# A change to a kernel

A Trainium2 kernel in raw Bass. Each change is traced through the code before it is run; then its result is given, and at the end why.

## The inputs

From the reference program:

~~~python
D_MODEL = 1024
BATCH = 1
SEQ = 1024
DEPTH = 1
DEC_BATCH = 1
DEC_SEQ = 1024
PAST_LEN = 128
GRID_W = 64
D_ATTN = D_MODEL // 2
HEAD_DIM = 64
N_Q_HEADS = D_ATTN // HEAD_DIM
N_KV_HEADS = 2
Q_PER_KV = N_Q_HEADS // N_KV_HEADS
KV_WIDTH = N_KV_HEADS * HEAD_DIM
Q_BLOCK = 128
ROPE_THETA = 10000.0
ROPE_SECTION = HEAD_DIM // 2
QK_EPS = 1e-6
D_LRU = D_MODEL - D_ATTN
N_LRU_HEADS = 8
LRU_HEAD_DIM = D_LRU // N_LRU_HEADS
CONV_WIDTH = 4
CONV_LEFT = CONV_WIDTH // 2
LRU_C = 8.0
D_MIX = D_ATTN + D_LRU
D_IN_PROJ = D_ATTN + 2 * KV_WIDTH + 2 * D_LRU
N_GROUPS = 4
EXPERTS_PER_GROUP = 4
N_EXPERTS = N_GROUPS * EXPERTS_PER_GROUP
TOP_K = 2
D_EXPERT = 256
LN_EPS = 1e-5
DEEPNORM_ALPHA = (2.0 * DEPTH) ** 0.25
DEEPNORM_BETA = (8.0 * DEPTH) ** -0.25
kernel_name = 'hymba_rglru_axial_gqa_hmoe_encoder'
~~~

The reference program's inputs, by name, type and shape:

~~~text
x_prompt: float32 [1, 1024, 1024]
x_sample: float32 [1, 1024, 1024]
ln_in_g: float32 [1024]
ln_in_b: float32 [1024]
w_in: float32 [1, 1024, 1792]
conv_w: float32 [1, 4, 512]
conv_b: float32 [1, 512]
lru_wa: float32 [1, 2, 8, 64, 64]
lru_ba: float32 [1, 2, 8, 64]
lru_wx: float32 [1, 2, 8, 64, 64]
lru_bx: float32 [1, 2, 8, 64]
lru_lambda: float32 [1, 2, 512]
q_norm_g: float32 [1, 64]
k_norm_g: float32 [1, 64]
attn_out_g: float32 [1, 512]
lru_out_g: float32 [1, 512]
w_out: float32 [1, 1024, 1024]
ln1_g: float32 [1, 1024]
ln1_b: float32 [1, 1024]
router_wg: float32 [1, 1024, 4]
router_bg: float32 [1, 4]
router_we: float32 [1, 1024, 4, 4]
router_be: float32 [1, 4, 4]
exp_w1: float32 [1, 16, 1024, 256]
exp_w3: float32 [1, 16, 1024, 256]
exp_w2: float32 [1, 16, 256, 1024]
ln2_g: float32 [1, 1024]
ln2_b: float32 [1, 1024]
~~~

## The kernel

This version passes the check below. Parts that the changes do not touch are left out, as marked.

~~~python
# ... lines 1 to 4 stand in the diff
F32 = mybir.dt.float32
BF16 = mybir.dt.bfloat16
F16 = mybir.dt.float16
F32R = mybir.dt.float32r
I32 = mybir.dt.int32
U32 = mybir.dt.uint32
ALU = mybir.AluOpType
ACT = mybir.ActivationFunctionType
AX = mybir.AxisListType.X
P = 128
D = 1024
# ... lines 16 to 18 left out
T = SEQS * SEQ
NT = T // P
# ... lines 21 to 38 left out
NE = G * E_IN_G
DE = 256
# ... lines 41 to 45 left out
MT = 2 * NT + NE
SLOTS = MT * P
LN_EPS = 1e-5
QK_EPS = 1e-6
LRU_C = 8.0
ALPHA = 2.0 ** 0.25
# ... lines 52 to 54 left out
class Chain:
    def __init__(self, eng, sem, done=0):
        self.eng, self.sem, self.done, self.n = eng, sem, done, 0
    def __call__(self, ins):
        self.n += 1
        ins.then_inc(self.sem, 1)
        self.eng.wait_ge(self.sem, self.done + self.n)
def rsqrt(dve, link, x, y, t, wide=False):
    rsqrt_guess(dve, link, x, y, t)
    rsqrt_steps(dve, link, x, y, t, wide)
# ... lines 65 to 68 left out
def rsqrt_steps(dve, link, x, y, t, wide=False):
    for _ in range(NEWTON):
        if x.shape[-1] == 1 and not wide:
# ... lines 72 to 82 left out
def build(nc, x, ln_in_g, ln_in_b, w_in, conv_w, conv_b, lru_wa, lru_ba, lru_wx, lru_bx, lru_lambda,
# ... lines 84 to 90 left out
    sum_dram = nc.dram_tensor("sum_dram", (T + P, D), F32, kind="Internal").ap()
# ... lines 92 to 94 left out
    with ExitStack() as whole, ExitStack() as to_routing:
        sb = lambda n, s, d=F32: whole.enter_context(nc.sbuf_tensor(n, s, d))
        of_stage, give_back = whole.enter_context(semaphores(nc))
# ... lines 98 to 100 left out
        with ExitStack() as kept:
# ... lines 102 to 153 left out
            late = lambda n, s: to_routing.enter_context(nc.sbuf_tensor("l_" + n, s, F32, side="right"))
            s_last = late("s_tile1", [P, DW])
            h1 = late("h1_tile", [P, D])
            gain, shift = late("ln1_g_b", [P, D]), late("ln1_b_b", [P, D])
            mv, rr = late("mv1", [P, 2]), late("rstds", [P, 2])
            last_shift = late("last_shift", [P, 1])
            h1_stored = sem("h1_stored")
            attend(nc, sem, lambda: (give_back('a_'), give_back('b_')), q_t, q_in, w_out, out_g, wo_hi_early, wo_lo_early, ln1_g, ln1_b, router_bg, router_be, r_w, w_r, ident, k_hi, k_lo, v_all, lru_dram, lru_sums, h_dram, q_dram, h1_dram, sum_dram,
                   logits, s_last, h1, gain, shift, mv, rr, last_shift, h1_stored)
        sb = lambda n, s, d=F32: whole.enter_context(nc.sbuf_tensor(n, s, d))
# ... lines 164 to 169 left out
        with ExitStack() as kept:
# ... lines 171 to 176 left out
            with ExitStack() as room:
# ... lines 178 to 181 left out
                tiles, hot_tile = r("tiles", [P, MT, 2 * NT], F16), r("hot_tile", [P, MT, 2 * NT], F16)
# ... lines 183 to 196 left out
        def sem(name):
            own.append(nc.alloc_semaphore(prefix + name))
            return own[-1]
# ... lines 200 to 208 left out
def project_xy(nc, sem, y_stored, x, ln_g, ln_b, w_in, ident, identr, xc_dram, y_dram, k_hi, k_lo, v_all, wq_raw, wq_hi, raw, wq_lo,
               spare, h_dram, ht_hi_dram, ht_lo_dram, lru_vectors, lru_rows, quarter_decay, nhalf_decay,
               router, r_w, w_r, ln_rows):
    with ExitStack() as ctx:
        sb = lambda n, s, d=F32: ctx.enter_context(nc.sbuf_tensor(n, s, d))
        ps = lambda n, s, d=F32: ctx.enter_context(nc.psum_tensor(n, s, d))
        NF = 2 * FT
        NB = 4
        BW = NF * P // NB
# ... lines 218 to 220 left out
        g_b, b_b = ln_rows
# ... lines 222 to 235 left out
        def small(*shape):
# ... lines 237 to 241 left out
        stats = small(2, 12)
        mv = small(2, 2)
        ln1_cols = small(2, KD)
        var, tmp, rstd, shift = [small(2) for n in range(4)]
# ... lines 246 to 254 left out
        x_in = [sem(f"x_tile_loaded{j}") for j in range(2)]
        dve_link = sem("dve_link_a")
        stats_done = sem("stats_done")
        xn_done = sem("normalised")
# ... lines 259 to 281 left out
        def _(sp):
            w_rows = w_in[0].rearrange("(k p) n -> p k n", p=P)[:, :, QKVW:QKVW + NF * P]
            def load_tile(t):
                sp.dma_start(xt[t % 2], x[t * P:(t + 1) * P, :]).then_inc(x_in[t % 2], 16)
            for t in range(2):
                load_tile(t)
            for b in range(NB):
                if b == 0:
                    sp.dma_start(g_b[:], row(ln_g, D)).then_inc(ln_sem, 16)
                    sp.dma_start(b_b[:], row(ln_b, D)).then_inc(ln_sem, 16)
# ... lines 292 to 323 left out
        def _(pe):
# ... lines 325 to 333 left out
            def project(c, f):
# ... lines 335 to 341 left out
                cols = slice(f * P, (f + 1) * P)
# ... lines 343 to 353 left out
        def _(act):
            def split(b):
                cols = slice(b * BW, (b + 1) * BW)
                act.wait_ge(w_in_sem[b], 16)
                act.activation(w_hi[:, :, cols], raw[:, :, cols], ACT.Copy).then_inc(hi_made, 1)
            def normalise(c):
                act.wait_ge(stats_done, c)
                for j in range(2):
                    act.activation(xt[j], xt[j], ACT.Identity, bias=shift[:, j:j + 1], scale=rstd[:, j:j + 1])\
                       .then_inc(xn_done, 1)
# ... lines 364 to 374 left out
            def store_turned(c):
                u = c % 2
                tiles = lambda dram: dram[2 * c:2 * c + 2].rearrange("j p n -> p j n")
                halves = lambda v: v[:, u, :].bitcast(F32).rearrange("p (j n) -> p j n", j=2)
                act.wait_ge(hi_done, 2 * c + 2)
                act.dma_start(tiles(ht_hi_dram), halves(k_hi)).then_inc(t_stored[u], 16)
                act.wait_ge(lo_done, 2 * c + 2)
                act.dma_start(tiles(ht_lo_dram), halves(k_lo)).then_inc(t_stored[u], 16)
# ... lines 383 to 461 left out
        def _(dve):
# ... lines 463 to 465 left out
            def split(f):
                cols = slice(f * P, (f + 1) * P)
# ... lines 468 to 470 left out
            def norms(c):
                for j in range(2):
                    dve.wait_ge(x_in[j], 16 * c + 16)
# ... lines 474 to 479 left out
                if c >= 2:
                    dve.wait_ge(xn_done, 2 * c - 2)
                link(dve.tensor_scalar(var[:], mv[:, :, 1], LN_EPS, None, ALU.add))
                rsqrt(dve, link, var[:], rstd[:], tmp[:])
                if c:
                    dve.scalar_tensor_tensor(shift[:], mv[:, :, 0], -1.0, rstd[:], ALU.mult, ALU.mult)\
                       .then_inc(stats_done, 1)
            def whole_norm():
                dve.wait_ge(ln_sem, 32)
                for t in range(2):
                    dve.scalar_tensor_tensor(ht[t], xt[t], mv[:, t, 0:1], g_b[:], ALU.subtract, ALU.mult).then_inc(hg_done, 1)
                    dve.wait_ge(hg_done, t + 1)
                    dve.scalar_tensor_tensor(ht[t], ht[t], rstd[:, t:t + 1], b_b[:], ALU.mult, ALU.add).then_inc(h_done, 1)
            def gain(c):
                for j in range(2):
                    t = 2 * c + j
                    dve.wait_ge(xn_done, t - 1)
                    dve.wait_ge(h_stored[j], 16 * c)
                    dve.wait_ge(tr_done, t - 1)
                    dve.tensor_tensor(ht[j], xt[j], g_b[:], ALU.mult).then_inc(hg_done, 1)
# ... lines 500 to 598 left out
def qkv_lru(nc, sem, clear_old, xy_stored, raw, w_hi, w_lo, spare, q_g, k_g, rope, ident, identr, ht_hi_dram, ht_lo_dram, k_hi, k_lo, v_all, q_dram,
            lru_wa, lru_wx, xc_dram, y_dram, lru_dram, gb, quarter_decay, nhalf_decay, lru_sums, w_out, r_w, w_r, h_dram,
            small_rooms, q_ahead, q_in, gains, out_g, wo_hi, wo_lo):
    with ExitStack() as ctx:
        sb = lambda n, s, d=F32: ctx.enter_context(nc.sbuf_tensor(n, s, d))
        ps = lambda n, s, d=F32: ctx.enter_context(nc.psum_tensor(n, s, d))
        SUMS = 800
        UNITS = [(s, f) for s in range(SEQS) for f in range(FT)]
        NU = len(UNITS)
        TILES = [NT - 1, NT - 2] + list(range(NT - 2))
        turned_last = lambda t: [v[:, 1, :].rearrange("p (j k n) -> p j k n", j=2, k=KD)[:, t % 2] for v in (k_hi, k_lo)]
        GROUPS = [[0]] + [[2 * g - 1, 2 * g] for g in range(1, NU)] + [[NT - 1]]
        NG = 4
        GH = 2 * NG
        hr, k_st, g_b, (ss, ms, tmp, rs) = small_rooms
# ... lines 614 to 675 left out
        x_in = [sem(f"lru_x_loaded{j}") for j in range(2)]
# ... lines 677 to 682 left out
        root_done = sem("root_done")
# ... lines 684 to 703 left out
        def _(sp):
# ... lines 705 to 728 left out
            rows = w_out[0].rearrange("(k p) n -> p k n", p=P)
# ... lines 730 to 785 left out
        def _(pe):
            def sums(n, out, first=SUMS):
                pe.wait_ge(ones_made, 1)
                pe.wait_ge(squared, n + 1)
                for c in range(TPS):
                    last = pe.matmul(out[:, first + c:first + c + 1], r[n % 2][:, 1, c * P:(c + 1) * P], ones[:, 0:1],
                                     start=True, stop=True)
                return last
# ... lines 794 to 891 left out
        def _(act):
# ... lines 893 to 911 left out
            def split(t):
# ... lines 913 to 916 left out
                rows = by_head(rt[u])
# ... lines 918 to 927 left out
            def evict_k(t):
# ... lines 929 to 932 left out
                cols = slice(TILES[t] * P, (TILES[t] + 1) * P)
# ... lines 934 to 952 left out
            def gate_tanhs(n, pair):
# ... lines 954 to 962 left out
                for b in (2 * pair, 2 * pair + 1):
                    act.wait_ge(gates_done, GH * n + b + 1)
                    act.activation(dst[:, d, b % 2 * 512:(b % 2 + 1) * 512], gp[b % 2][:], ACT.Tanh,
                                   bias=gb[:, 2 * d + of_input, f:f + 1], scale=0.5).then_inc(sig_done, 1)
            def decays(n):
# ... lines 968 to 976 left out
                for d in range(2):
                    nhalf = nhalf_decay[:, d, f:f + 1]
                    act.activation(a[:, d], a[:, d], ACT.Exp, bias=nhalf, scale=nhalf).then_inc(da_done, 1)
            def root(n):
# ... lines 981 to 1128 left out
        def _(pool):
# ... lines 1130 to 1136 left out
            for kind in range(2):
                gain = g_b[:, kind:kind + 1, :]
# ... lines 1139 to 1159 left out
            def split(t):
                u = t % 2
                rows = by_head(rt[u])
# ... lines 1163 to 1175 left out
def attend(nc, sem, clear_old, q_t, q_in, w_out, out_g, w_hi_early, w_lo_early, ln_g, ln_b, router_bg, router_be, r_w, w_r, ident,
           k_hi, k_lo, v_all, lru_dram, lru_sums, h_dram, q_dram, h1_dram, sum_dram, logits,
           s_last, h1, g_b, b_b, mv, rr, last_shift, h1_stored):
    with ExitStack() as ctx:
        sb = lambda n, s, d=F32: ctx.enter_context(nc.sbuf_tensor("d_" + n, s, d))
        ps = lambda n, s, d=F32: ctx.enter_context(nc.psum_tensor("d_" + n, s, d))
# ... lines 1182 to 1194 left out
        var = sb("vars", [P, 2])
# ... lines 1196 to 1220 left out
        tmp = sb("tmp_a", [P, 2])
        hb = sb("h_tile", [P, DW])
        stats = sb("stats1", [P, 12])
# ... lines 1224 to 1261 left out
        stats_done = sem("ln1_half_stats_done")
        ln_done = sem("ln1_stats_done")
        xn_done = sem("ln1_normalised")
# ... lines 1265 to 1509 left out
        def _(dve):
            dve.memset(ones[:], 1.0).then_inc(ones_made, 1)
            dve.memset(var[:], 1.0).then_inc(ones_made, 1)
# ... lines 1513 to 1560 left out
            def add_parts(t, u, i):
# ... lines 1562 to 1566 left out
                dve.reciprocal(rinv[:, pair], rsum[:, u, pair]).then_inc(rinv_done, 1)
# ... lines 1568 to 1580 left out
            def half_stats(t, half):
                dve.nop(nofuse=True)
                dve.bn_stats(stats[:, 6 * half:6 * half + 6], s_t[t][:, 512 * half:512 * half + 512]).then_inc(stats_done, 1)
            def norm_start(link, t, post, late):
                if late:
                    dve.wait_ge(stats_done, 2 * (t - 1))
# ... lines 1587 to 1592 left out
                if late:
                    dve.wait_ge(xn_done, t - 1)
                some = slice(0 if post else 1, 2)
                rsqrt_guess(dve, link, var[:, some], rr[:, some], tmp[:, some])
            def norm_end(link, t, post, late):
                some = slice(0 if post else 1, 2)
                rsqrt_steps(dve, link, var[:, some], rr[:, some], tmp[:, some], wide=True)
                if late:
                    dve.tensor_scalar(shift1[:], mv[:, 0:1], rr[:, 1:2], -1.0, ALU.mult, ALU.mult).then_inc(ln_done, 1)
# ... lines 1602 to 1620 left out
            def aux(t, u, h, post, late):
# ... lines 1622 to 1646 left out
                if h == 5 and late:
                    dve.wait_ge(ln_done, t - 1)
# ... lines 1649 to 1669 left out
            dve.wait_ge(ln_done, t - 1)
# ... lines 1671 to 1676 left out
            for cut in range(3):
                dve.wait_ge(attn_proj, cut + 1)
                add_attn(0, cut, last_out[3 + cut]).then_inc(sum_made, 1)
                if cut:
# ... lines 1681 to 1683 left out
                    dve.bn_stats(stats[:, 6 * half:6 * half + 6], s[:, halves[half]]).then_inc(last_stats, 1)
            dve.wait_ge(last_stats, 2)
            dve.nop(nofuse=True)
            dve.wait_ge(xn_done, t)
# ... lines 1688 to 1693 left out
        def _(pool):
            def affine(t, u):
                pool.wait_ge(xn_done, t + 2)
                pool.wait_ge(h1_stored, 32 * t + 32)
                for half in range(2):
                    part = slice(half * 512, (half + 1) * 512)
                    pool.tensor_tensor(h1[:, part], s_t[u][:, part], g_b[:, part], ALU.mult).then_inc(hg_done, 1)
# ... lines 1701 to 1717 left out
def route(nc, sem, logits, lists, tile_expert, split_next, before_last, last_tile, h1_dram, sum_dram,
          exp_w1, exp_w3, exp_w2, up_w, down_w, last_rows, h1_stored, ix, xg, gathered, room, banks,
          w_in, up_hi_made, down_hi_made, tables_done, while_listed, sb):
    lanes, hot_lane, tiles, hot_tile, picked = room
# ... lines 1722 to 1742 left out
    both = sb("both", [P, NT, NE], BF16)
# ... lines 1744 to 1800 left out
    spread = sem("numbers_spread")
# ... lines 1802 to 1804 left out
    rows, g_b, b_b, row_shift, rr = last_rows
    rows_normal = sem("last_rows_normalised")
    def on_pool(pool):
        link = Chain(pool, pool_link)
# ... lines 1809 to 1813 left out
        link(pool.affine_select(out=tri_f[:], in_=tri_f[:], compare_op=ALU.is_gt, fill=-1.0, base=0,
                                pattern=[[1, P]], channel_multiplier=-1))
# ... lines 1816 to 1832 left out
        pool.tensor_tensor(rows[:, 0:D], rows[:, 0:D], b_b[:], ALU.add).then_inc(last_h1, 2)
# ... lines 1834 to 1841 left out
        pool.wait_ge(h1_stored, 32 * NT + 32)
# ... lines 1843 to 1849 left out
    def on_sp(sp):
        load_expert(sp, exp_w1, exp_w3, exp_w2, up_w[0], down_w[0], 0, 0, w_in[0])
        sp.wait_ge(last_h1, 2)
        for dst in (h1_dram, sum_dram):
            sp.dma_start(dst[T - P:T, 0:D], last_rows[0][:, 0:D]).then_inc(h1_stored, 16)
        load_expert(sp, exp_w1, exp_w3, exp_w2, up_w[0], down_w[0], 1, 1, w_in[1])
    def on_act(act):
        act.activation(rows[:, 0:D], rows[:, 0:D], ACT.Identity, bias=row_shift[:], scale=rr[:, 1:2]).then_inc(rows_normal, 1)
# ... lines 1858 to 1860 left out
        act.activation(lanes[:], lane_f[:].unsqueeze(2).broadcast_to([P, P, PAIRS]), ACT.Copy).then_inc(spread, 1)
        act.wait_ge(gap_done, 1)
        act.activation(x2[:], gap[:], ACT.Exp).then_inc(x2_done, 1)
        act.activation(tiles[:], tile_f[:].unsqueeze(2).broadcast_to([P, MT, PAIRS]), ACT.Copy).then_inc(spread, 1)
# ... lines 1865 to 1870 left out
    def on_dve(dve):
        link = Chain(dve, dve_link)
# ... lines 1873 to 1903 left out
        dve.reciprocal(m2[:], m1[:]).then_inc(weights_ready, 1)
# ... lines 1905 to 1925 left out
        dve.wait_ge(spread, 2)
        NP = PAIRS // PARTS
        for n in range(PARTS):
            some = slice(n * NP, (n + 1) * NP)
            link(dve.tensor_tensor(hot_tile[:, :, some], part[:, 1, some].unsqueeze(1).broadcast_to([P, MT, NP]),
                                   tiles[:, :, some], ALU.is_equal))
# ... lines 1932 to 1938 left out
        link(dve.scalar_tensor_tensor(past[:], tiles[:, :, 0:NE], float(P), upto[:].unsqueeze(1).broadcast_to([P, MT, NE]),
# ... lines 1940 to 1954 left out
        evens = tiles[:, :, 0].rearrange("p (n u) -> p n u", u=2)[:, :, 0]
# ... lines 1956 to 1980 left out
def experts(nc, sem, logits, exp_w1, exp_w3, exp_w2, up_w, down_w, ident, lists, tile_expert, split_next, before_last, last_tile,
            h1_dram, sum_dram, ix, xg, last_rows, h1_stored, room, sum_rows, rows_in, norm_rows, ln_g, ln_b, out):
    with ExitStack() as ctx:
        sb = lambda n, s, d=F32: ctx.enter_context(nc.sbuf_tensor("e_" + n, s, d))
        ps = lambda n, s, d=F32: ctx.enter_context(nc.psum_tensor("e_" + n, s, d))
        scratch = ctx.enter_context(ExitStack())
        HALF = KD // 2
        UP_PARTS = 4
# ... lines 1989 to 1993 left out
        t_all = ps("t_ps", [P, KD, P])
        t_ps = [t_all[:, c * HALF:(c + 1) * HALF] for c in range(2)]
        y_all = ps("y_ps", [P, D])
        y_ps = [y_all[:, c * 512:(c + 1) * 512] for c in range(2)]
        a_ps = ps("a_ps", [P, 2 * DE])
        h_ps = ps("h_ps", [P, KE, P])
        go = sem("go")
        ix_done = sem("index_ready")
        x_in = [sem(f"rows_gathered{u}") for u in range(2)]
# ... lines 2003 to 2013 left out
        xl_done = [sem(f"xt_lo_done{c}") for c in range(2)]
# ... lines 2015 to 2021 left out
        yt_done = [sem(f"yt_done{c}") for c in range(2)]
        gate_done = sem("gate_ready")
        own_done = sem("own_gate_taken")
        y_added = sem("y_added")
        banks = (y_ps[0][:, 0:NE * NT], y_ps[1][:, 0:NE * NT], a_ps[:], h_ps[:].rearrange("p k n -> p (k n)")[:, 0:MT])
        route_pool, route_sp, route_act, route_dve, route_pe = route(
            nc, sem, logits, lists, tile_expert, split_next, before_last, last_tile, h1_dram, sum_dram, exp_w1, exp_w3, exp_w2,
            up_w, down_w, last_rows, h1_stored, ix, xg, x_in, room, banks, w_in, up_hi_made, down_hi_made, tables_done, lambda dve: first_tile_free(dve),
            lambda n, s, d=F32: scratch.enter_context(nc.sbuf_tensor("r_" + n, s, d)))
        scratch.close()
        own_gate = [sb(f"own_gate{u}", [P, 1]) for u in range(2)]
        xt_hi = [sb(f"xt_hi{u}", [P, KD, P], F32R) for u in range(2)]
        xt_lo = [sb(f"xt_lo{u}", [P, KD, P], F32R) for u in range(2)]
        sg = sb("sg", [P, DE])
        hid = sb("hid", [P, DE])
        ht_hi = sb("ht_hi", [P, KE, P], F32R)
        ht_lo = sb("ht_lo", [P, KE, P], F32R)
        sx = [sb(f"sx{u}", [P, 1], U32) for u in range(2)]
        gate = [sb(f"gate{u}", [P, 1]) for u in range(2)]
        yt = [sb(f"yt{u}", [P, D]) for u in range(2)]
# ... lines 2042 to 2048 stand in the diff
        def expert_of(eng, j):
            return eng.value_load(tile_expert[0:1, bass.ds(j, 1)], min_val=0, max_val=NE - 1)
        def to_split(eng, j):
            return eng.value_load(split_next[0:1, bass.ds(j, 1)], min_val=0, max_val=NE - 1)
        up_lo_parts = ((up_lo_made, UP_PARTS - 1), (up_lo_pool, 1))
        down_lo_parts = ((down_lo_made, DOWN_PARTS - 1), (down_lo_pool, 1))
        lo_parts = up_lo_parts + down_lo_parts
        def make_up_lo(eng, e, i, made):
            rows = slice(i * (KD // UP_PARTS), (i + 1) * (KD // UP_PARTS))
            eng.wait_ge(up_hi_made, UP_PARTS * e + i + 1)
            eng.nop(nofuse=True)
            eng.tensor_tensor(buffer(up_lo, e, rows), buffer(up_raw, e, rows), buffer(up_hi, e, rows).bitcast(F32),
                              ALU.subtract).then_inc(made, 1)
        def make_down_lo(eng, e, k, made):
            row_k = slice(k, k + 1)
            eng.wait_ge(down_hi_made, DOWN_PARTS * e + k + 1)
            eng.nop(nofuse=True)
            eng.tensor_tensor(buffer(down_lo, e, row_k), buffer(down_raw, e, row_k),
                              buffer(down_hi, e, row_k).bitcast(F32), ALU.subtract).then_inc(made, 1)
        def run_tiles(eng, begin, ahead, split_first, up, turn, down, turn_hid, split_rest, last_down=None, turned_first=None,
                      keep=None):
            def tile(j, u, is_first=False):
                begin(j, u)
                e = to_split(eng, j) if split_first or split_rest else None
                if split_first:
                    with eng.If(e > 0):
# ... lines 2075 to 2083 left out
                if split_rest:
                    with eng.If(e > 0):
                        split_rest(e)
            eng.wait_ge(tables_done, 1)
            last = eng.value_load(last_tile[0:1, 0:1], min_val=NE - 1, max_val=MT - 1)
            last_expert = expert_of(eng, last) if last_down else None
# ... lines 2090 to 2095 left out
            def pair(n, then=None):
                with eng.If(last > 2 * n):
# ... lines 2098 to 2102 left out
            with eng.Fori(1, MT // 4) as n:
                pair(2 * n, lambda: pair(2 * n + 1))
            if keep:
                keep(last, 1, eng.value_load(before_last[0:1, 0:1], min_val=NE - 2, max_val=MT - 2))
# ... lines 2107 to 2113 left out
        def first_tile_free(dve):
# ... lines 2115 to 2117 left out
            for c in range(2):
                dve.sem_inc(xl_done[c], 1)
# ... lines 2120 to 2142 left out
        def _(pool):
            def ahead(j, u):
                pool.wait_ge(ix_done, j + 1)
                pool.nop(nofuse=True)
                pool.indirect_dma_start(xg[u][:], None, h1_dram, bass.IndirectOffsetOnAxis(ix[u][:, 0:1], 0))\
                    .then_inc(x_in[u], 16)
# ... lines 2149 to 2151 left out
            def down(j, u):
                pool.wait_ge(gate_done, j + 1)
                pool.nop(nofuse=True)
                pool.wait_ge(yt_done[0], j + 2)
                pool.nop(nofuse=True)
                pool.wait_ge(yt_done[1], j + 2)
# ... lines 2158 to 2160 left out
                pool.indirect_dma_start(sum_dram, bass.IndirectOffsetOnAxis(sx[u][:, 0:1], 0), yt[u][:], None,
# ... lines 2162 to 2167 left out
            pool.wait_ge(x_in[1], 8 * last + 24)
            pool.nop(nofuse=True)
            pool.wait_ge(x_in[0], 8 * last + 40)
            pool.nop(nofuse=True)
        @block.tensor
        def _(pe):
            def turn(j, u):
                pe.wait_ge(x_in[u], 8 * (j - u) + 16)
                for c in range(2):
                    pe.wait_ge(xl_done[c], j + 1)
# ... lines 2178 to 2181 left out
            def up(j, u):
# ... lines 2183 to 2185 left out
                for k in range(KD):
# ... lines 2187 to 2191 left out
                    if k % HALF == 0:
                        pe.wait_ge(xl_done[k // HALF], j + 2)
                    w = [buffer(part, e, slice(k, k + 1)).rearrange("p o n -> p (o n)") for part in (up_hi, up_lo)]
                    last = three_pass(pe, a_ps[:], (xt_hi[u][:, k, :], xt_lo[u][:, k, :]), w, k == 0, k == KD - 1)
# ... lines 2196 to 2207 left out
            def down_with(j, u, e):
# ... lines 2209 to 2211 left out
                for c in range(2):
                    pe.wait_ge(yt_done[c], j + 1)
                    for k in range(KE):
                        w = [buffer(part, e, slice(k, k + 1)).rearrange("p o n -> p (o n)")[:, c * 512:(c + 1) * 512]
# ... lines 2216 to 2222 left out
        def _(act):
            act.sem_inc(go, 1)
            for c in range(2):
                act.sem_inc(yt_done[c], 1)
            def split_up(e, parts):
                for i in parts:
                    rows = slice(i * (KD // UP_PARTS), (i + 1) * (KD // UP_PARTS))
                    act.wait_ge(go, 1)
                    act.activation(buffer(up_hi, e, rows), buffer(up_raw, e, rows), ACT.Copy).then_inc(up_hi_made, 1)
# ... lines 2232 to 2234 left out
            def split_rest(e):
                for k in range(DOWN_PARTS):
                    act.wait_ge(go, 1)
                    act.activation(buffer(down_hi, e, slice(k, k + 1)), buffer(down_raw, e, slice(k, k + 1)), ACT.Copy)\
# ... lines 2239 to 2242 left out
            def up(j, u):
                act.wait_ge(a_done, j + 2)
                act.wait_ge(hid_done, j + 1)
                act.activation(sg[:], a_ps[:, 0:DE], ACT.Silu).then_inc(sg_done, 1)
# ... lines 2247 to 2250 left out
            def down(j, u):
                act.wait_ge(gate_done, j + 1)
                for c in range(2):
                    act.wait_ge(y_done[c], j + 1)
                    act.activation(yt[u][:, c * 512:(c + 1) * 512], y_ps[c], ACT.Copy, scale=gate[u][:, 0:1])\
                       .then_inc(yt_done[c], 1)
# ... lines 2257 to 2264 left out
        def _(dve):
            def index(j, u):
                dve.nop(nofuse=True)
                dve.tensor_copy(ix[u][:], lists[:, bass.ds(j, 1)]).then_inc(ix_done, 1)
            def ahead(j, u):
                dve.wait_ge(t_done[1], j - 1)
                dve.wait_ge(own_done, j - 1)
                index(j, u)
# ... lines 2273 to 2280 left out
            def up(j, u):
                dve.wait_ge(sg_done, j + 1)
                dve.tensor_tensor(hid[:], sg[:], a_ps[:, DE:2 * DE], ALU.mult).then_inc(hid_done, 1)
            def turn(j, u):
                for c in range(2):
                    part = slice(c * HALF, (c + 1) * HALF)
                    dve.wait_ge(xh_done[c], j + 1)
                    dve.tensor_tensor(xt_lo[u][:, part], t_ps[c], xt_hi[u][:, part].bitcast(F32), ALU.subtract)\
                       .then_inc(xl_done[c], 1)
# ... lines 2290 to 2292 left out
                dve.tensor_copy(own_gate[u][:], xg[u][:, bass.ds(e + D, 1)]).then_inc(own_done, 1)
# ... lines 2294 to 2296 left out
            def keep(j, u, landed=None):
                need(dve, y_added, 16 * (j - 1 if landed is None else landed))
                dve.nop(nofuse=True)
                dve.tensor_copy(gate[u][:], own_gate[u][:])
                dve.nop(nofuse=True)
                dve.tensor_copy(sx[u][:], lists[:, bass.ds(j, 1)]).then_inc(gate_done, 1)
            def rest_of_first():
                make_up_lo(dve, 0, UP_POOL, up_lo_pool)
                make_down_lo(dve, 0, 0, down_lo_made)
                make_down_lo(dve, 0, 1, down_lo_pool)
            route_dve(dve)
# ... lines 2308 to 2347 stand in the diff
    xn_done = sem("rows_normalised")
    xg_done = sem("row_gain_done")
    o_done = sem("rows_done")
    own_gain = sem("dve_row_gain_done")
    own_done = sem("dve_rows_done")
    total_done = sem("total_done")
# ... lines 2354 to 2381 stand in the diff
        pe.wait_ge(consts, 2)
        pe.wait_ge(rows_in, 32)
        for n, (row, taken, behind) in enumerate(((g_row, xl_done, 3), (b_row, yt_done, 2))):
            for half, cols in enumerate(HALVES):
# ... lines 2386 to 2476 stand in the diff
            if n:
                act.wait_ge(sums_done, n)
            act.activation(junk, x[t], ACT.Copy, accum_out=total[g][:, i:i + 1]).then_inc(total_done, 1)
            act.wait_ge(total_done, n + 1)
            act.activation(less_mean[g][:, i:i + 1], total[g][:, i:i + 1], ACT.Copy, scale=-1.0 / D).then_inc(mean_done, 1)
            act.wait_ge(mean_done, n + 1)
            act.activation(junk, x[t], ACT.Square, bias=less_mean[g][:, i:i + 1],
# ... lines 2484 to 2490 stand in the diff
        act.activation(warm[:], eps[:], ACT.Sqrt)
        for n, kept in enumerate((g_b, b_b)):
            for half, cols in enumerate(HALVES):
# ... lines 2494 to 2530 stand in the diff
          "router_we", "router_be", "exp_w1", "exp_w3", "exp_w2", "ln2_g", "ln2_b"]
def rope_table():
    import numpy as np
    grid_w, theta, half = 64, 10000.0, HD // 4
    inv_freq = (theta ** (-np.arange(half, dtype=np.float32) / half)).astype(np.float32)
    pos = np.arange(SEQ)
    tab = np.zeros((P, TPS, 2, 2, 2, half), np.float32)
    for sec, where in enumerate((pos // grid_w, pos % grid_w)):
        ang = where.astype(np.float32)[:, None] * inv_freq
        cos = np.cos(ang).reshape(TPS, P, half).transpose(1, 0, 2)
# ... lines 2541 to 2545 left out
def kernel(**inputs):
    import numpy as np
    import concourse.bacc as bacc
    from concourse.bass_utils import run_bass_kernel_spmd
# ... lines 2550 to 2559 left out
~~~

## The check

Each version is built for the chip and then run in the instruction-level simulator with its race detector on. The run must end, and the outputs must be finite and agree with the reference within bounds. A version can fail by a data race, a semaphore race, a deadlock, NaN or inf, wrong values, a read of memory that it has not written, or a refusal by the build. The simulator fills memory that was never written with NaN and refuses most reads of bytes that still belong to an earlier tile.

## Change 1, to the kernel above

~~~diff
--- before.py
+++ after.py
@@ -1,4 +1,5 @@
 import math
+from collections import Counter
 from contextlib import ExitStack, contextmanager
 import concourse.bass as bass
 from concourse import mybir
@@ -2042,7 +2043,7 @@
         silu_ready = sb("silu_ready", [P, 1])
         norm_pool, norm_sp_rows, norm_sp, norm_act, norm_dve, norm_pe = last_norm(
             nc, sem, ln_g, ln_b, sum_dram, out, sum_rows, rows_in, norm_rows,
-            (t_all[:].rearrange("p k n -> p (k n)"), y_all[:]), (h1_stored, xl_done, yt_done), sb, ps)
+            (t_all[:].rearrange("p k n -> p (k n)"), y_all[:]), a_ps[:], (h1_stored, xl_done, yt_done), sb, ps)
         block = ctx.enter_context(nc.Block())
         def buffer(w, e, rows):
             return w[:, bass.ds(e % 2, 1), rows, :].rearrange("p o k n -> p (o k) n")
@@ -2308,40 +2309,44 @@
             split_first(0)
             run_tiles(dve, skip, ahead, split_first, up, turn, skip, turn_hid, split_rest, turned_first=rest_of_first, keep=keep)
             norm_dve(dve)
-def last_norm(nc, sem, ln_g, ln_b, sum_dram, out, x, x_in, rows, wide, ended, sb, ps):
-    SIZES = (2, 2, 4, 4, 2, 2)
+def last_norm(nc, sem, ln_g, ln_b, sum_dram, out, x, x_in, rows, wide, spare_bank, ended, sb, ps):
+    SIZES = (2, 2, 4, 4, 4)
     GT = max(SIZES)
     FIRSTS = [sum(SIZES[:g]) for g in range(len(SIZES))]
     NG = len(SIZES)
-    POOL_GAIN = (0, 1, 2, 4)
-    DVE_ALL = (3, 6, 9, 11, 14, 15)
-    ACT_SUMS = (3, 5)
-    SUMMED = [t for g in ACT_SUMS for t in range(FIRSTS[g], FIRSTS[g] + SIZES[g])]
-    ON_ACT = (0, 1, 2, 4, 5, 7, 12, 13, 8, 10)
-    SHARED = [t for t in ON_ACT if t not in POOL_GAIN]
-    STORES = (0, 3, 1, 2, 6, 4, 5, 7, 12, 9, 13, 11, 8, 14, 10, 15)
+    ACT_SUMS = (1, 4)
+    LOADS = (1, 0, 9, 3, 8, 11, 10, 2, 4, 12, 14, 5, 7, 15, 6, 13)
+    STORES = (0, 3, 1, 2, 10, 8, 9, 6, 7, 4, 11, 14, 5, 13, 12, 15)
+    ORDER = (0, 1, 3, 2, 4)
+    MEASURED = (1, 0, 9, 8, 11, 10, 4, 7, 5, 6)
+    SUMMED = (3, 2, 12, 14, 13, 15)
+    NORMALISED = (0, 1, 10, 9, 11, 5, 4, 13, 12, 15)
+    POOL_GAIN = (0, 1, 10, 9, 11, 5)
+    POOL_DONE = (0, 1, 10, 9, 11, 5, 12)
+    DVE_GAIN = (4, 13, 12, 15)
+    OWN_GAIN = (3, 2, 8, 14, 6, 7)
+    DVE_DONE = (3, 2, 8, 6, 7, 4, 14, 13, 15)
     g_row, b_row, g_b, b_b, junk = rows
     h1_stored, xl_done, yt_done = ended
     ones = sb("c_ones", [1, P])
     eps = sb("c_eps", [P, 1])
     warm = sb("c_warm", [P, 1])
-    stats = [sb(f"c_stats{j}", [P, GT, 12]) for j in range(2)]
-    root = [sb(f"c_root{g}", [P, GT]) for g in range(NG)]
-    small = [ps(f"c_small{j}", [P, 8, GT]) for j in range(2)]
+    stats = [None if g in ACT_SUMS else sb(f"c_stats{g}", [P, GT, 12]) for g in range(NG)]
+    BANK = (0, 0, 1, 2, 0)
+    banks = [ps("c_small0", [P, 512])[:], ps("c_small1", [P, 512])[:], spare_bank]
+    small = [banks[BANK[g]][:, 4 * GT * g:4 * GT * (g + 1)].rearrange("p (m n) -> p m n", m=4) for g in range(NG)]
     mv = [s[:, 0:2, :].rearrange("p m n -> p (m n)").rearrange("p (n m) -> p n m", m=2) for s in small]
     nhalf, tmp = [[s[:, m, :] for s in small] for m in (2, 3)]
-    guess = sb("c_guess", [P, GT])
-    rstd = [sb(f"c_rstd{g}", [P, GT]) for g in range(NG)]
-    shift = [sb(f"c_shift{g}", [P, GT]) for g in range(NG)]
-    less_mean = [sb(f"c_less_mean{g}", [P, GT]) for g in range(NG)]
-    total = [sb(f"c_total{g}", [P, GT]) for g in range(NG)]
-    spread_sum = [sb(f"c_spread_sum{g}", [P, GT]) for g in range(NG)]
+    root, guess, rstd, shift, less_mean, total, spread_sum = [
+        [sb(f"c_{n}{g}", [P, GT]) for g in range(NG)]
+        for n in ("root", "guess", "rstd", "shift", "less_mean", "total", "spread_sum")]
     rows_in = sem("norm_rows_loaded")
     consts = sem("norm_constants_made")
     spread = sem("norm_rows_spread")
     kept_done = sem("norm_rows_in_sbuf")
     pool_gain = sem("pool_gain_done")
     link_done = sem("norm_dve_link")
+    stats_done = sem("row_stats_done")
     mv_done = sem("mean_var_done")
     root_done = sem("norm_root_done")
     ln_done = sem("norm_stats_done")
@@ -2354,28 +2359,32 @@
     mean_done = sem("less_mean_done")
     sums_done = sem("row_sums_done")
     stored = sem("stored")
-    NORMS = (0, 1, 2, 4, 3, 5)
-    FROM_STATS = [g for g in NORMS if g not in ACT_SUMS]
     HALVES = [slice(512 * half, 512 * half + 512) for half in range(2)]
     def place(t):
         g = max(g for g in range(NG) if FIRSTS[g] <= t)
         return g, t - FIRSTS[g]
+    def measured(eng, g):
+        tiles = range(FIRSTS[g], FIRSTS[g] + SIZES[g])
+        if g in ACT_SUMS:
+            eng.wait_ge(sums_done, max(SUMMED.index(t) for t in tiles) + 1)
+        else:
+            eng.wait_ge(mv_done, max(MEASURED.index(t) for t in tiles) + 1)
     def on_sp_rows(sp):
         sp.wait_ge(h1_stored, 32 * NT + 32)
         for dst, src in ((g_row, ln_g), (b_row, ln_b)):
             sp.dma_start(dst, src.rearrange("(o n) -> o n", o=1)).then_inc(rows_in, 16)
     def on_sp(sp):
-        for t in range(NT):
+        for t in LOADS:
             sp.dma_start(x[t], sum_dram[t * P:(t + 1) * P, :]).then_inc(x_in[t], 16)
         for t in STORES[:-1]:
-            if t in DVE_ALL:
-                sp.wait_ge(own_done, DVE_ALL.index(t) + 1)
+            if t in DVE_DONE:
+                sp.wait_ge(own_done, DVE_DONE.index(t) + 1)
             else:
-                sp.wait_ge(o_done, ON_ACT.index(t) + 1)
+                sp.wait_ge(o_done, POOL_DONE.index(t) + 1)
             sp.dma_start(out[t * P:(t + 1) * P, :], x[t]).then_inc(stored, 16)
         t = STORES[-1]
         for half, cols in enumerate(HALVES):
-            sp.wait_ge(own_done, len(DVE_ALL) + half)
+            sp.wait_ge(own_done, len(DVE_DONE) + half)
             sp.dma_start(out[t * P:(t + 1) * P, cols], x[t][:, cols]).then_inc(stored, 16)
         sp.wait_ge(stored, 16 * NT + 16)
     def on_pe(pe, last):
@@ -2386,91 +2395,160 @@
                 pe.wait_ge(taken[half], last + behind)
                 pe.matmul(wide[n][:, cols], ones[:], row[:, cols], start=True, stop=True).then_inc(spread, 1)
     def on_dve(dve):
-        link = Chain(dve, link_done)
-        def moments(t):
+        links = Counter()
+        guess_at, half_at, tmp_at, rstd_at = {}, {}, {}, {}
+        def linked(ins):
+            links["done"] += 1
+            ins.then_inc(link_done, 1)
+            return links["done"]
+        def stats_of(t):
             g, i = place(t)
-            j = NORMS.index(g) % 2
             dve.wait_ge(x_in[t], 16)
             for half, cols in enumerate(HALVES):
-                last = dve.bn_stats(stats[j][:, i, 6 * half:6 * half + 6], x[t][:, cols])
-            if i == SIZES[g] - 1:
-                link(last)
-                for i in range(SIZES[g]):
-                    last = dve.bn_aggr(mv[j][:, i], stats[j][:, i])
-                last.then_inc(mv_done, 1)
-        def norm(g):
-            j, n = NORMS.index(g) % 2, SIZES[g]
-            mean, var = mv[j][:, 0:n, 0], mv[j][:, 0:n, 1]
-            dve.wait_ge(root_done, NORMS.index(g) + 1)
-            link(dve.reciprocal(guess[:, 0:n], root[g][:, 0:n]))
+                last = dve.bn_stats(stats[g][:, i, 6 * half:6 * half + 6], x[t][:, cols])
+            last.then_inc(stats_done, 1)
+        def mean_var(t):
+            g, i = place(t)
+            dve.wait_ge(stats_done, MEASURED.index(t) + 1)
+            dve.bn_aggr(mv[g][:, i], stats[g][:, i]).then_inc(mv_done, 1)
+        def halve(g):
+            n = SIZES[g]
+            measured(dve, g)
             if g in ACT_SUMS:
-                link(dve.tensor_scalar(nhalf[j][:, 0:n], spread_sum[g][:, 0:n], -0.5 / D, -0.5 * LN_EPS / ALPHA ** 2,
-                                       ALU.mult, ALU.add))
+                ins = dve.tensor_scalar(nhalf[g][:, 0:n], spread_sum[g][:, 0:n], -0.5 / D, -0.5 * LN_EPS / ALPHA ** 2,
+                                        ALU.mult, ALU.add)
             else:
-                link(dve.tensor_scalar(nhalf[j][:, 0:n], var, LN_EPS / ALPHA ** 2, -0.5, ALU.add, ALU.mult))
-            link(dve.tensor_tensor(tmp[j][:, 0:n], nhalf[j][:, 0:n], guess[:, 0:n], ALU.mult))
-            link(dve.tensor_tensor(tmp[j][:, 0:n], tmp[j][:, 0:n], guess[:, 0:n], ALU.mult))
-            link(dve.scalar_tensor_tensor(rstd[g][:, 0:n], tmp[j][:, 0:n], 1.5, guess[:, 0:n], ALU.add, ALU.mult))
+                ins = dve.tensor_scalar(nhalf[g][:, 0:n], mv[g][:, 0:n, 1], LN_EPS / ALPHA ** 2, -0.5, ALU.add, ALU.mult)
+            half_at[g] = linked(ins)
+        def invert(g):
+            n = SIZES[g]
+            dve.wait_ge(root_done, ORDER.index(g) + 1)
+            guess_at[g] = linked(dve.reciprocal(guess[g][:, 0:n], root[g][:, 0:n]))
+        def step_one(g):
+            n = SIZES[g]
+            dve.wait_ge(link_done, max(half_at[g], guess_at[g]))
+            tmp_at[g] = linked(dve.tensor_tensor(tmp[g][:, 0:n], nhalf[g][:, 0:n], guess[g][:, 0:n], ALU.mult))
+        def step_two(g):
+            n = SIZES[g]
+            dve.wait_ge(link_done, tmp_at[g])
+            tmp_at[g] = linked(dve.tensor_tensor(tmp[g][:, 0:n], tmp[g][:, 0:n], guess[g][:, 0:n], ALU.mult))
+        def step_three(g):
+            n = SIZES[g]
+            dve.wait_ge(link_done, tmp_at[g])
+            rstd_at[g] = linked(dve.scalar_tensor_tensor(rstd[g][:, 0:n], tmp[g][:, 0:n], 1.5, guess[g][:, 0:n],
+                                                         ALU.add, ALU.mult))
+        def shifts(g):
+            n = SIZES[g]
+            dve.wait_ge(link_done, rstd_at[g])
             if g in ACT_SUMS:
                 for i in range(n):
                     last = dve.tensor_scalar(shift[g][:, i:i + 1], rstd[g][:, i:i + 1], less_mean[g][:, i:i + 1], None,
                                              ALU.mult)
-                last.then_inc(ln_done, 1)
-                return
-            dve.tensor_scalar(less_mean[g][:, 0:n], mean, -1.0, None, ALU.mult)
-            dve.scalar_tensor_tensor(shift[g][:, 0:n], mean, -1.0, rstd[g][:, 0:n], ALU.mult, ALU.mult)\
-               .then_inc(ln_done, 1)
+            else:
+                mean = mv[g][:, 0:n, 0]
+                dve.tensor_scalar(less_mean[g][:, 0:n], mean, -1.0, None, ALU.mult)
+                last = dve.scalar_tensor_tensor(shift[g][:, 0:n], mean, -1.0, rstd[g][:, 0:n], ALU.mult, ALU.mult)
+            last.then_inc(ln_done, 1)
+        def own_gain_of(t):
+            g, i = place(t)
+            if g in ACT_SUMS:
+                dve.wait_ge(sums_done, SUMMED.index(t) + 1)
+            else:
+                dve.wait_ge(ln_done, ORDER.index(g) + 1)
+            dve.scalar_tensor_tensor(x[t], x[t], less_mean[g][:, i:i + 1], wide[0], ALU.add, ALU.mult).then_inc(own_gain, 1)
+        def own_rest_of(t):
+            g, i = place(t)
+            dve.wait_ge(ln_done, ORDER.index(g) + 1)
+            dve.wait_ge(own_gain, OWN_GAIN.index(t) + 1)
+            dve.scalar_tensor_tensor(x[t], x[t], rstd[g][:, i:i + 1], wide[1], ALU.mult, ALU.add).then_inc(own_done, 1)
         def gain(t):
-            dve.wait_ge(spread, 2)
-            dve.wait_ge(xn_done, ON_ACT.index(t) + 1)
+            dve.wait_ge(xn_done, NORMALISED.index(t) + 1)
             dve.tensor_tensor(x[t], x[t], wide[0], ALU.mult).then_inc(xg_done, 1)
-        def whole(t, pieces=(slice(0, D),)):
-            g, i = place(t)
-            dve.wait_ge(spread, 4)
-            dve.wait_ge(ln_done, NORMS.index(g) + 1)
-            dve.scalar_tensor_tensor(x[t], x[t], less_mean[g][:, i:i + 1], wide[0], ALU.add, ALU.mult).then_inc(own_gain, 1)
-            dve.wait_ge(own_gain, DVE_ALL.index(t) + 1)
+        def offset(t, pieces=(slice(0, D),)):
+            dve.wait_ge(xg_done, DVE_GAIN.index(t) + 1)
             for cols in pieces:
-                dve.scalar_tensor_tensor(x[t][:, cols], x[t][:, cols], rstd[g][:, i:i + 1], wide[1][:, cols],
-                                         ALU.mult, ALU.add).then_inc(own_done, 1)
+                dve.tensor_tensor(x[t][:, cols], x[t][:, cols], wide[1][:, cols], ALU.add).then_inc(own_done, 1)
         dve.memset(ones[:], 1.0).then_inc(consts, 1)
         dve.memset(eps[:], LN_EPS / ALPHA ** 2).then_inc(consts, 1)
-        moments(0)
-        moments(1)
-        moments(2)
-        norm(0)
-        moments(3)
-        moments(4)
-        norm(1)
-        moments(5)
-        moments(6)
-        moments(7)
-        whole(3)
-        moments(12)
-        norm(2)
-        moments(13)
-        whole(6)
-        norm(4)
-        for t in (5, 7, 12, 13):
-            gain(t)
-        norm(3)
-        whole(9)
-        gain(8)
-        gain(10)
-        whole(11)
-        norm(5)
-        whole(14)
-        whole(15, HALVES)
+        stats_of(1)
+        stats_of(0)
+        mean_var(1)
+        mean_var(0)
+        stats_of(9)
+        invert(0)
+        halve(0)
+        mean_var(9)
+        step_one(0)
+        step_two(0)
+        step_three(0)
+        shifts(0)
+        stats_of(8)
+        mean_var(8)
+        stats_of(11)
+        dve.wait_ge(spread, 4)
+        own_gain_of(3)
+        stats_of(10)
+        mean_var(11)
+        mean_var(10)
+        stats_of(4)
+        mean_var(4)
+        halve(1)
+        own_gain_of(2)
+        invert(1)
+        invert(3)
+        halve(3)
+        step_one(1)
+        step_one(3)
+        step_two(1)
+        step_two(3)
+        step_three(1)
+        step_three(3)
+        shifts(1)
+        shifts(3)
+        own_rest_of(3)
+        stats_of(7)
+        own_gain_of(8)
+        mean_var(7)
+        stats_of(5)
+        stats_of(6)
+        mean_var(5)
+        mean_var(6)
+        own_rest_of(2)
+        invert(2)
+        halve(2)
+        own_gain_of(14)
+        step_one(2)
+        own_rest_of(8)
+        step_two(2)
+        step_three(2)
+        shifts(2)
+        own_gain_of(6)
+        own_gain_of(7)
+        halve(4)
+        invert(4)
+        own_rest_of(6)
+        step_one(4)
+        own_rest_of(7)
+        step_two(4)
+        gain(4)
+        step_three(4)
+        offset(4)
+        shifts(4)
+        own_rest_of(14)
+        gain(13)
+        gain(12)
+        offset(13)
+        gain(15)
+        offset(15, HALVES)
     def on_act(act):
         def take_root(g):
-            j, n = NORMS.index(g) % 2, SIZES[g]
+            n = SIZES[g]
+            measured(act, g)
             if g in ACT_SUMS:
-                act.wait_ge(sums_done, SUMMED.index(FIRSTS[g]) + n)
                 act.activation(root[g][:, 0:n], spread_sum[g][:, 0:n], ACT.Sqrt, bias=eps[:], scale=1.0 / D)\
                    .then_inc(root_done, 1)
-                return
-            act.wait_ge(mv_done, FROM_STATS.index(g) + 1)
-            act.activation(root[g][:, 0:n], mv[j][:, 0:n, 1], ACT.Sqrt, bias=eps[:]).then_inc(root_done, 1)
+            else:
+                act.activation(root[g][:, 0:n], mv[g][:, 0:n, 1], ACT.Sqrt, bias=eps[:]).then_inc(root_done, 1)
         def sums(t):
             (g, i), n = place(t), SUMMED.index(t)
             act.wait_ge(x_in[t], 16)
@@ -2484,7 +2562,7 @@
                            accum_out=spread_sum[g][:, i:i + 1]).then_inc(sums_done, 1)
         def normalise(t):
             g, i = place(t)
-            act.wait_ge(ln_done, NORMS.index(g) + 1)
+            act.wait_ge(ln_done, ORDER.index(g) + 1)
             act.activation(x[t], x[t], ACT.Identity, bias=shift[g][:, i:i + 1], scale=rstd[g][:, i:i + 1])\
                .then_inc(xn_done, 1)
         act.wait_ge(consts, 2)
@@ -2494,37 +2572,50 @@
                 act.wait_ge(spread, 2 * n + half + 1)
                 act.activation(kept[:, cols], wide[n][:, cols], ACT.Copy).then_inc(kept_done, 1)
         take_root(0)
+        sums(3)
         normalise(0)
         normalise(1)
+        sums(2)
         take_root(1)
-        normalise(2)
-        sums(8)
-        sums(9)
+        take_root(3)
+        sums(12)
+        normalise(10)
+        normalise(9)
+        normalise(11)
+        sums(14)
         take_root(2)
-        sums(10)
+        sums(13)
+        sums(15)
+        take_root(4)
+        normalise(5)
         normalise(4)
-        normalise(5)
-        take_root(4)
-        normalise(7)
-        sums(11)
+        normalise(13)
         normalise(12)
-        normalise(13)
-        take_root(3)
-        sums(14)
-        normalise(8)
-        normalise(10)
-        sums(15)
-        take_root(5)
+        normalise(15)
     def on_pool(pool):
-        pool.wait_ge(kept_done, 4)
-        for n, t in enumerate(ON_ACT):
+        def gain(t):
+            pool.wait_ge(xn_done, NORMALISED.index(t) + 1)
+            pool.tensor_tensor(x[t], x[t], g_b, ALU.mult).then_inc(pool_gain, 1)
+        def offset(t):
             if t in POOL_GAIN:
-                pool.wait_ge(xn_done, n + 1)
-                pool.tensor_tensor(x[t], x[t], g_b, ALU.mult).then_inc(pool_gain, 1)
                 pool.wait_ge(pool_gain, POOL_GAIN.index(t) + 1)
             else:
-                pool.wait_ge(xg_done, SHARED.index(t) + 1)
+                pool.wait_ge(xg_done, DVE_GAIN.index(t) + 1)
             pool.tensor_tensor(x[t], x[t], b_b, ALU.add).then_inc(o_done, 1)
+        pool.wait_ge(kept_done, 4)
+        gain(0)
+        gain(1)
+        offset(0)
+        offset(1)
+        gain(10)
+        gain(9)
+        offset(10)
+        gain(11)
+        offset(9)
+        gain(5)
+        offset(11)
+        offset(5)
+        offset(12)
     return on_pool, on_sp_rows, on_sp, on_act, on_dve, on_pe
 _NAMES = ["ln_in_g", "ln_in_b", "w_in", "conv_w", "conv_b", "lru_wa", "lru_ba", "lru_wx", "lru_bx", "lru_lambda",
           "q_norm_g", "k_norm_g", "attn_out_g", "lru_out_g", "w_out", "ln1_g", "ln1_b", "router_wg", "router_bg",
~~~

### Trace

1. The hunks in order.
- Import of `Counter`.
- Call of `last_norm`: new argument `a_ps[:]` as `spare_bank`.
- Head: `SIZES` becomes (2,2,4,4,4); new order tuples; `stats` per group; `small[g]` cut from `c_small0`, `c_small1`, `spare_bank`; `guess` per group.
- New semaphore `stats_done`.
- `measured`; loads follow `LOADS`; stores wait on `own_done` or `o_done`.
- `on_dve` is split into small steps, with `links` counting `link_done`.
- `take_root` uses `measured` and `normalise` uses `ORDER`; new ACT order.
- `on_pool` gets an explicit order.

2. Groups and banks. `FIRSTS` = 0,2,4,8,12: g0={0,1}, g1={2,3}, g2={4..7}, g3={8..11}, g4={12..15}. `small[g]` covers columns 16g to 16g+16: g0, g1, g4 in `c_small0` (0-16, 16-32, 64-80), g2 in `c_small1` (32-48), g3 in `a_ps` (48-64). PSUM: `t_ps` 2 banks, `y_ps` 2, `a_ps` 1, `h_ps` at most 1 (KE*128 with DE=256), two `c_small` of 2 KiB: 8 banks. All PSUM writes are fp32.

3. Do the tuples match program order?
- `mean_var`: 1,0,9,8,11,10,4,7,5,6 = `MEASURED`; `stats_of` runs in the same order.
- `sums`: 3,2,12,14,13,15 = `SUMMED`.
- `normalise`: 0,1,10,9,11,5,4,13,12,15 = `NORMALISED`.
- `take_root` and `shifts`: 0,1,3,2,4 = `ORDER`.
- `own_gain_of`: 3,2,8,14,6,7 = `OWN_GAIN`.
- `own_done`: 3,2,8,6,7, `offset(4)`, 14, `offset(13)`, then two halves of 15, giving 9 and 10. The final waits are `len(DVE_DONE) + half` = 9, 10.
- DVE `gain`: 4,13,12,15. Pool gain 0,1,10,9,11,5; pool offset 0,1,10,9,11,5,12. All equal their tuples.
- `DVE_DONE` (9) plus `POOL_DONE` (7) name all 16 tiles once; `LOADS` and `STORES` each hold 16 distinct tiles.

4. Deadlock? ACT `take_root(0)` needs `mv_done` 2, given before DVE `invert(0)`. `own_gain_of(3)` needs `sums_done` 1, which ACT gives right after root 0. `halve(1)` needs `sums_done` 2; ACT first passes `normalise(0)`, needing `ln_done` 1 from the earlier `shifts(0)`. `take_root(3)` needs `mv_done` 6, from `mean_var(10)`, ahead of `invert(1)`. `normalise(10)` needs `ln_done` 3 from `shifts(3)`, which needs only roots 1 and 3. `take_root(2)` needs `mv_done` 10, ahead of `invert(2)`. `halve(4)` needs `sums_done` 6; `sums(15)` depends on no later DVE step. `gain(4)` needs `xn_done` 7, needing `ln_done` 4 from `shifts(2)`. `gain(13)` follows `shifts(4)`. No cycle forms.

5. PSUM bank sharing between ACT and DVE. The Trainium skill, page "PSUM — Partial Sum Buffer", states that two engines in one bank and quadrant collide, reads included, whatever the columns. ACT touches `small` only in `take_root` of g0, g3, g2.
- `take_root(0)` reads `c_small0` after `mv_done` 2. The next DVE access to that bank is `halve(0)`, behind `invert(0)`, which waits `root_done` 1. `stats_of(9)` touches SBUF only.
- `take_root(3)` reads `a_ps` after `mv_done` 6. In that window DVE runs `mean_var(4)` (`c_small1`) and `halve(1)` (`c_small0`); `halve(3)` follows `invert(3)` with `root_done` 3.
- `take_root(2)` reads `c_small1` after `mv_done` 10; `halve(2)` follows `invert(2)` with `root_done` 4.
- `wide`: ACT copies `wide[0]`, `wide[1]` into `g_b`, `b_b` before `take_root(0)`. The first DVE read, `own_gain_of(3)`, comes after the waits on `root_done` 1 and `sums_done` 1, both raised by ACT instructions queued after the copies; the same page gives ScalarE a strict FIFO queue. `spread` 4 orders the PE writes.
Each window is shut by a printed wait.

6. Does `mean_var(9)` write `a_ps` while the expert phase uses it? DVE's last reader is `up`, earlier on the same engine and behind `sg_done`, which follows the Silu read, itself behind `a_done`. The line that raises `a_done` is left out. DVE also waits on `x_in[9]`, a load of `sum_dram` after the expert sums. Columns 48-64 are written by `bn_aggr`, `halve` and `step_one` before each read, so stale expert data is not consumed.

7. Same-engine chains on DVE. The Trainium skill, page "VectorE: DVE Perf Modes", warns that a same-engine read after write needs a semaphore.
- `mean_var` waits `stats_done`; `halve` waits `mv_done` or `sums_done` through `measured`.
- Links for g0: invert 1, halve 2, step_one waits 2 and gives 3, then 4, 5, `shifts` waits 5.
- g1/g3: halve(1) 6, invert(1) 7, invert(3) 8, halve(3) 9; step_one(1) waits 7, step_one(3) waits 9; only DVE raises `link_done`, so every count names one instruction.
- `less_mean[g]` for g3 is written just before the instruction that raises `ln_done`; `own_gain_of(8)` waits `ln_done` 3, tiles 6 and 7 wait 4. For g1 and g4 ACT writes it under `mean_done` before the Square that raises `sums_done`.
- Operands with both inputs in PSUM? `step_one` and `step_two` read one PSUM tensor and SBUF `guess`; `shifts` reads `mean` and SBUF `rstd`; `own_gain_of`, `offset` read one `wide`. All are legal, and Pool reads SBUF only.

8. In-place writes of `x[t]` against earlier readers.
- `own_gain_of(3)`, `(2)`, `(14)` wait `sums_done` 1, 2, 4, raised by the Square that last reads the tile. `take_root` reads `spread_sum`, not `x`.
- `own_gain_of(8)`, `(6)`, `(7)` follow `mean_var` of the tile, which waited `stats_done` 4, 10, 8.
- `normalise(t)` waits `ln_done` of its group, downstream of all statistics of that group; for 13, 12, 15 `ln_done` 5 follows `sums_done` 6.
- `own_rest_of(14)` waits `ln_done` 5 and `own_gain` 4.
- Pool `offset(12)` waits `xg_done` 3; the other pool offsets wait `pool_gain`.
No tile is both normalised on ACT and in `OWN_GAIN`.

9. `junk` is written twice per `sums`. Trip n waits `sums_done` n, then `total_done` and `mean_done` n+1, with n the index in `SUMMED`, which step 3 matched to issue order.

10. Values. `own_gain_of` before `rstd` gives (x − mean)·g, then ·rstd + b, which is the norm. For summed groups `shift` = rstd·less_mean; for the others −mean·rstd. Only columns 0:n are read.

11. Removed waits. `spread` 2 in `gain` and `spread` 4 in `whole` are replaced by one `dve.wait_ge(spread, 4)` ahead of every `wide` read. `Chain` waits are replaced as in step 7. SBUF grows by a few hundred bytes per partition (three `stats` of 192 bytes instead of two, five `guess`).

12. Weighing. Counts, orders and bank windows all close. The riskiest new accesses are the ACT read of `a_ps` in `take_root(3)`, closed by `dve.wait_ge(root_done, ORDER.index(g) + 1)` in `invert(3)` ahead of `halve(3)`, and the first DVE write into `a_ps`, which rests partly on lines left out. The version is expected to pass.

Verdict before the run: it passes the check (chance of passing: 80 in 100).

### Result

The version passed the check. It also gave the right result on a Trainium2 chip.

## Why change 1 passed

A near version failed with a data race:

~~~text
PsumBankConflict: PSUM bank conflict (core 0): Activation READ(e_c_small) and the earlier DVE WRITE(e_c_small) both use PSUM bank 6, partitions 0-31, and nothing orders them: the earlier instruction is DVE instruction #2106 and engine Activation is only synchronized with DVE instructions through #2103.
[cut]
~~~

From that version to this one:

~~~diff
--- before.py
+++ after.py
@@ -2044,5 +2044,5 @@
         norm_pool, norm_sp_rows, norm_sp, norm_act, norm_dve, norm_pe = last_norm(
             nc, sem, ln_g, ln_b, sum_dram, out, sum_rows, rows_in, norm_rows,
-            (t_all[:].rearrange("p k n -> p (k n)"), y_all[:]), (h1_stored, xl_done, yt_done), sb, ps)
+            (t_all[:].rearrange("p k n -> p (k n)"), y_all[:]), a_ps[:], (h1_stored, xl_done, yt_done), sb, ps)
         block = ctx.enter_context(nc.Block())
         def buffer(w, e, rows):
@@ -2310,5 +2310,5 @@
             run_tiles(dve, skip, ahead, split_first, up, turn, skip, turn_hid, split_rest, turned_first=rest_of_first, keep=keep)
             norm_dve(dve)
-def last_norm(nc, sem, ln_g, ln_b, sum_dram, out, x, x_in, rows, wide, ended, sb, ps):
+def last_norm(nc, sem, ln_g, ln_b, sum_dram, out, x, x_in, rows, wide, spare_bank, ended, sb, ps):
     SIZES = (2, 2, 4, 4, 4)
     GT = max(SIZES)
@@ -2333,7 +2333,9 @@
     warm = sb("c_warm", [P, 1])
     stats = [None if g in ACT_SUMS else sb(f"c_stats{g}", [P, GT, 12]) for g in range(NG)]
-    small = ps("c_small", [P, NG, 4, GT])
-    mv = [small[:, g, 0:2, :].rearrange("p m n -> p (m n)").rearrange("p (n m) -> p n m", m=2) for g in range(NG)]
-    nhalf, tmp = [[small[:, g, m, :] for g in range(NG)] for m in (2, 3)]
+    BANK = (0, 0, 1, 2, 0)
+    banks = [ps("c_small0", [P, 512])[:], ps("c_small1", [P, 512])[:], spare_bank]
+    small = [banks[BANK[g]][:, 4 * GT * g:4 * GT * (g + 1)].rearrange("p (m n) -> p m n", m=4) for g in range(NG)]
+    mv = [s[:, 0:2, :].rearrange("p m n -> p (m n)").rearrange("p (n m) -> p n m", m=2) for s in small]
+    nhalf, tmp = [[s[:, m, :] for s in small] for m in (2, 3)]
     root, guess, rstd, shift, less_mean, total, spread_sum = [
         [sb(f"c_{n}{g}", [P, GT]) for g in range(NG)]
@@ -2474,6 +2476,6 @@
         mean_var(0)
         stats_of(9)
+        invert(0)
         halve(0)
-        invert(0)
         mean_var(9)
         step_one(0)
@@ -2490,5 +2492,4 @@
         mean_var(10)
         stats_of(4)
-        halve(3)
         mean_var(4)
         halve(1)
@@ -2496,4 +2497,5 @@
         invert(1)
         invert(3)
+        halve(3)
         step_one(1)
         step_one(3)
@@ -2513,6 +2515,6 @@
         mean_var(6)
         own_rest_of(2)
+        invert(2)
         halve(2)
-        invert(2)
         own_gain_of(14)
         step_one(2)
~~~

The weak place is ACT's `Sqrt` in `take_root`, which reads `mv[g]` from PSUM while DVE works on. The Trainium skill, page "PSUM — Partial Sum Buffer", gives the rule: two engines in one bank and quadrant collide, whatever the columns.

The near version held all groups in one bank, `c_small`, and ran `halve(0)` before `invert(0)`. `halve` waits only on `measured`, the same `mv_done` count ACT waits on, so its write of `nhalf` is unordered with ACT's read. The message names no group. The gap from #2103 to #2106 fits `mean_var(0)`, the two `bn_stats` of `stats_of(9)`, then `halve(0)`, likely the pair. `mean_var(10)`, `stats_of(4)`, `halve(3)` has the same gap but comes later.

Here `invert(g)` precedes `halve(g)` for groups 0, 3 and 2, so `dve.wait_ge(root_done, ORDER.index(g) + 1)` holds the write until ACT's read is done. The old `norm(g)` opened with such a wait on `root_done`. `BANK = (0, 0, 1, 2, 0)` covers what still runs while ACT may be reading: between `mean_var(10)` and `invert(3)`, `mean_var(4)` writes `c_small1` and `halve(1)` writes `c_small0`, while `take_root(3)` reads `spare_bank`. Either measure alone is not run.

The trace in hindsight. Step 5 decided it: it took each PSUM read of `take_root` and found the `root_done` wait (1, 3, 4) ahead of the next DVE access to that bank, the ordering the near version lacked. Step 11 overstates "SBUF grows by a few hundred bytes per partition": one more `stats` (192) and four more `guess` (64), less one entry of 16 bytes in each of six lists (96), give 160 before padding. Step 2 inferred `KE` and `KD`, which are not printed; the build accepted the PSUM total. Step 6 rested on left-out lines (`a_done`, the order of the loads after the expert sums); the run reported no conflict on `a_ps`.

To carry over. When a reordering splits a DVE chain whose small statistics live in PSUM and ACT reads them, list for each ACT read every DVE access to the same bank between the count ACT waits on and DVE's wait for that read's completion. Each such access must be ordered with that read, as by a place behind that wait, or leave its bank and quadrant; different columns do not separate them.
